# A change to a kernel

A Trainium2 kernel in raw Bass. Each change is traced through the code before it is run; then its result is given, and at the end why.

## The inputs

From the reference program:

~~~python
D_MODEL = 2048
BATCH = 1
SEQ = 256
DEPTH = 1
EPS = 1e-6
Q_BLOCK = 128
NEG = -1e30
MLA_HEADS = 8
MLA_Q_RANK = 512
MLA_KV_RANK = 256
MLA_NOPE = 128
MLA_ROPE = 64
MLA_V = 128
ROPE_THETA = 10000.0
NSA_HEADS = 16
NSA_KV_GROUPS = 2
NSA_HPG = NSA_HEADS // NSA_KV_GROUPS
NSA_DK = 64
NSA_DV = 64
CMP_LEN = 32
CMP_STRIDE = 16
CMP_HIDDEN = 256
SEL_LEN = 64
SEL_TOPK = 16
WINDOW = 512
FORCE_BONUS = 1e4
NSA_KV_WIDTH = NSA_KV_GROUPS * (NSA_DK + NSA_DV)
MIX_WIDTH = MLA_HEADS * MLA_V + NSA_HEADS * NSA_DV
MLP_HIDDEN = 4 * D_MODEL
IN_SIZES = (MLA_Q_RANK, MLA_KV_RANK, MLA_ROPE, NSA_HEADS * NSA_DK,
            NSA_KV_WIDTH, NSA_KV_WIDTH, NSA_KV_WIDTH, 3 * NSA_HEADS)
IN_WIDTH = sum(IN_SIZES)
kernel_name = "hybrid_mla_nsa_block"
_drawn_inputs = setup_inputs
def setup_inputs(seed: int = 0) -> dict:
    key = jax.random.key(seed)
    ks = jax.random.split(key, 24)
    f32 = jnp.float32
    def w(k, shape, fan_in):
        return jax.random.normal(k, shape, f32) * (fan_in ** -0.5)
    def gain(k, shape):
        return 1.0 + 0.02 * jax.random.normal(k, shape, f32)
    L = DEPTH
    return {
        "x": jax.random.normal(ks[0], (BATCH, SEQ, D_MODEL), f32),
        "positions": jnp.broadcast_to(jnp.arange(SEQ, dtype=jnp.int32), (BATCH, SEQ)),
        "attn_norm_w": gain(ks[1], (L, D_MODEL)),
        "w_in": w(ks[2], (L, D_MODEL, IN_WIDTH), D_MODEL),
        "mla_q_norm_w": gain(ks[3], (L, MLA_Q_RANK)),
        "mla_w_uq": w(ks[4], (L, MLA_Q_RANK, MLA_HEADS * (MLA_NOPE + MLA_ROPE)), MLA_Q_RANK),
        "mla_kv_norm_w": gain(ks[5], (L, MLA_KV_RANK)),
        "mla_w_ukv": w(ks[6], (L, MLA_KV_RANK, MLA_HEADS * (MLA_NOPE + MLA_V)), MLA_KV_RANK),
        "cmp_pos_k": 0.1 * jax.random.normal(ks[7], (L, CMP_LEN, NSA_DK), f32),
        "cmp_pos_v": 0.1 * jax.random.normal(ks[8], (L, CMP_LEN, NSA_DV), f32),
        "cmp_w1_k": w(ks[9], (L, CMP_LEN * NSA_DK, CMP_HIDDEN), CMP_LEN * NSA_DK),
        "cmp_w2_k": w(ks[10], (L, CMP_HIDDEN, NSA_DK), CMP_HIDDEN),
        "cmp_w1_v": w(ks[11], (L, CMP_LEN * NSA_DV, CMP_HIDDEN), CMP_LEN * NSA_DV),
        "cmp_w2_v": w(ks[12], (L, CMP_HIDDEN, NSA_DV), CMP_HIDDEN),
        "mla_out_norm_w": gain(ks[13], (L, MLA_HEADS * MLA_V)),
        "nsa_out_norm_w": gain(ks[14], (L, NSA_HEADS * NSA_DV)),
        "w_o": w(ks[15], (L, MIX_WIDTH, D_MODEL), MIX_WIDTH),
        "mlp_norm_w": gain(ks[16], (L, D_MODEL)),
        "w_up": w(ks[17], (L, D_MODEL, MLP_HIDDEN), D_MODEL),
        "w_down": w(ks[18], (L, MLP_HIDDEN, D_MODEL), MLP_HIDDEN),
        "final_norm_w": gain(ks[19], (D_MODEL,)),
    }
def setup_inputs(seed=0):
    import zlib
    import numpy as np
    out = dict(_drawn_inputs(seed))
    spreads = {}
    factors = {'mla_q_norm_w': 5.986,
     'mla_kv_norm_w': 3.747,
     'cmp_pos_k': 8.0,
     'mla_out_norm_w': 5.162,
     'nsa_out_norm_w': 5.519,
     'mlp_norm_w': 3.818,
     'final_norm_w': 2.929}
    for name, (base, spread) in spreads.items():
        noise = np.random.default_rng([zlib.crc32(name.encode()), seed]).standard_normal(out[name].shape)
        drawn = base * np.exp(spread * noise) if base else spread * noise
        out[name] = __import__('jax').numpy.asarray(drawn.astype(out[name].dtype))
    for name, factor in factors.items():
        out[name] = (out[name] * factor).astype(out[name].dtype)
    return out
~~~

## The kernel

This version passes the check below. Parts that the changes do not touch are left out, as marked.

~~~python
from contextlib import ExitStack
import numpy as np
import concourse.bass as bass
from concourse import mybir
F32 = mybir.dt.float32
F32R = mybir.dt.float32r
I32 = mybir.dt.int32
ALU = mybir.AluOpType
ACT = mybir.ActivationFunctionType
AX = mybir.AxisListType
P = 128
T, D = 256, 2048
TT = T // P
KT = D // P
EPS = 1e-6
# ... lines 16 to 44 left out
G = 8
GC = 16
# ... lines 47 to 101 left out
def build(nc, a, out):
    with ExitStack() as ctx:
# ... lines 104 to 109 left out
        X_AT = (nc.sbuf_base + 31) // 32 * 32
# ... lines 111 to 140 left out
        ident, wcols, ones, r1, r1q, rc, rm, rn, ssq, root_w, A_AT = seq(
            F_AT, ("ident", [P, P], F32), ("wcols", [P, NPRM], F32), ("ones", [P, 1], F32), ("r1", [P, TT], F32),
            ("r1q", [P, TT], F32), ("rc", [P, 4], F32), ("rm", [P, TT], F32), ("rn", [P, TT], F32),
            ("ssq", [P, 16], F32), ("root_w", [P, 4], F32))
# ... lines 145 to 177 left out
        x_sb, _ = seq(C_END, ("x_sb", [P, TT, D], F32))
        h_sb, e = seq(Q_AT, ("h_sb", [P, TT, D], F32))
        assert e <= R_AT
        sink2, e = seq(C_END, ("sink2", [P, D], F32))
        assert e <= Q_AT
        acc, hid, e = seq(A_AT, ("acc", [P, TT, D], F32), ("hid", [P, 8, T], F32))
        assert e <= M_AT, (e, M_AT)
        fw, hidZ, e = seq(X_AT, ("fw", [P, D], F32), ("hidZ", [P, 2, 8, T], F32R))
        assert e <= Y_AT
        ps = ctx.enter_context(nc.psum_tensor("ps", [P, 8, 512], F32))
        flat = ps[:, :, :].rearrange("p b n -> p (b n)")
        def bank(b, n=512, p0=0, p1=P):
            return ps[p0:p1, b, 0:n]
        def pairs(ap):
            return ap.rearrange("p (k t) -> p k t", k=2)
        def sems(*names):
            return [ctx.enter_context(nc.semaphore(n)) for n in names]
        x_in = sems("x_in0", "x_in1", "x_in2", "x_in3")
        x_first, = sems("x_first")
        raw_in = sems(*[f"raw_in{n}" for n in range(RAW)])
        prm0_in, prm_in, cst_in, w2_in, h_in, fw_in, stored = sems("prm0_in", "prm_in", "cst_in", "w2_in", "h_in", "fw_in", "stored")
        hi_done, half_hi, lo_done, w_used, w_half = sems("hi_done", "half_hi", "lo_done", "w_used", "w_half")
        first_done, head_in, head_hi, head_lo = sems("first_done", "head_in", "head_hi", "head_lo")
        next_in, = sems("next_in")
        act_free, dve_free = sems("act_free", "dve_free")
        pool_c, dve_c = sems("pool_c", "dve_c")
        consts, warm, tables, prm_t, wcols_ok = sems("consts", "warm", "tables", "prm_t", "wcols_ok")
        xt_t, xt_hi, xt_lo, ct_t, ct_hi, ct_lo = sems("xt_t", "xt_hi", "xt_lo", "ct_t", "ct_hi", "ct_lo")
        ssq_ok, rs_ok, ang_ok, sin_ok = sems("ssq_ok", "rs_ok", "ang_ok", "sin_ok")
        c_norm, kpe_ok, qpe_out, qpr_ok, qn_out, kn_out, v_out = sems(
            "c_norm", "kpe_ok", "qpe_out", "qpr_ok", "qn_out", "kn_out", "v_out")
        kv_t, kv_out, qp_t, qp_out, blk_f, blk_hi, blk_ok = sems(
            "kv_t", "kv_out", "qp_t", "qp_out", "blk_f", "blk_hi", "blk_ok")
        v_zero, v_pad, half_ok = sems("v_zero", "v_pad", "half_ok")
        qn_lo, kh_ok, kn_lo, kp_lo, qs_hi, qs_lo = sems("qn_lo", "kh_ok", "kn_lo", "kp_lo", "qs_hi", "qs_lo")
        kd_ok, gexp, gate_ok, q_in, q_hi, q_lo, k_hi, rbc_ok, rr_t, rr_ok = sems(
            "kd_ok", "gexp", "gate_ok", "q_in", "q_hi", "q_lo", "k_hi", "rbc_ok", "rr_t", "rr_ok")
        g_sq, g_in, g_th, g_ok, g_t, g_turned, k_t, k_ok = sems(
            "g_sq", "g_in", "g_th", "g_ok", "g_t", "g_turned", "k_t", "k_ok")
        cs_t, cs_in, cs_sub, cs_exp, pc_ok, cb_ok = sems("cs_t", "cs_in", "cs_sub", "cs_exp", "pc_ok", "cb_ok")
        bias_ok, score_t, score_m, exp_ok, prob_ok, pt_t, pt_out, o_t = sems(
            "bias_ok", "score_t", "score_m", "exp_ok", "prob_ok", "pt_t", "pt_out", "o_t")
        y_out, y_sq, y_hi, y_lo, sq_sum, ysum_t, ysum_ok, yr_ok, guessed = sems(
            "y_out", "y_sq", "y_hi", "y_lo", "sq_sum", "ysum_t", "ysum_ok", "yr_ok", "guessed")
# ... lines 222 to 228 stand in the diff
        ukv = a["mla_w_ukv"][0].rearrange("(k p) (h e) -> p k h e", p=P, e=NOPE + MV)
        wo = a["w_o"][0].rearrange("(k p) n -> p k n", p=P)
        up = a["w_up"][0].rearrange("(k p) (g m n) -> p k g m n", p=P, g=G, m=2)
        dn = a["w_down"][0].rearrange("(g k p) n -> p g k n", p=P, g=G)
        cw1 = [a[n][0].rearrange("(k p) n -> p k n", p=P) for n in ("cmp_w1_k", "cmp_w1_v")]
        def chunk(c):
# ... lines 235 to 262 left out
        LOOP0 = MLP0 + 8
        assert raw_slot(LOOP0) == 0 and split_slot(LOOP0) == 0
        def loads(c):
            return sum(len(chunk(k)[0]) for k in range(c % RAW, c + 1, RAW))
        LOADS0 = [loads(LOOP0 - RAW + s) for s in range(RAW)]
        x_rows = a["x"][0].rearrange("(t p) d -> t p d", p=P)
        o_rows = out[0].rearrange("(t p) d -> t p d", p=P)
# ... lines 270 to 276 left out
        def _(sp):
            sp.dma_start(prm0[:, :], a["attn_norm_w"][0].rearrange("(r p) -> r p", p=P)).then_inc(prm0_in, 16)
            def load_x(q):
                for t in range(TT):
                    part = slice(512 * q if q else 256, 512 * q + 512)
                    sp.dma_start(x_sb[:, t, part], x_rows[t][:, part]).then_inc(x_in[q], 16)
            for c in range(LOOP0):
                if c >= RAW:
                    sp.wait_ge(lo_done, c - RAW + 1)
                src, (b, w) = chunk(c)
                dst = raw[:, raw_slot(c), 0:b * w].rearrange("p (b w) -> p b w", b=b)
                if c < 2:
                    for k, landed in enumerate(((head_in, next_in)[c], raw_in[raw_slot(c)])):
                        sp.dma_start(dst[:, k, :], src[0][:, k, :]).then_inc(landed, 16)
                elif len(src) == 1:
                    sp.dma_start(dst, src[0]).then_inc(raw_in[raw_slot(c)], 16)
                else:
                    for k, piece in enumerate(src):
                        sp.dma_start(dst[:, k, :].rearrange("p (h e) -> p h e", h=piece.shape[1]), piece)\
# ... lines 296 to 298 left out
                if c == RAW - 1:
                    for src, row, n in TABLE:
                        sp.dma_start(prm[row - KT:row - KT + n, :], src).then_inc(prm_in, 16)
                    sp.dma_start(posi[:, :], a["positions"].rearrange("b (t p) -> p (b t)", p=P),
                                  allow_slow_non_contiguous=True).then_inc(cst_in, 16)
                    sp.dma_start(invf[:, :], a["inv_freq"].rearrange("(o d) -> o d", o=1).broadcast_to((P, HALF))).then_inc(cst_in, 16)
                    for twice in range(2):
                        sp.dma_start(w2k[:, :, twice, :], a["cmp_w2_k"][0].rearrange("(k p) n -> p k n", p=P)).then_inc(w2_in, 16)
                    sp.dma_start(w2v[:, :, :], a["cmp_w2_v"][0].rearrange("(k p) n -> p k n", p=P)).then_inc(w2_in, 16)
                if c == WO_M + 4:
                    sp.wait_ge(y_lo, MH)
                    for t in range(TT):
                        sp.dma_start(h_sb[:, t, :], x_rows[t]).then_inc(h_in, 16)
            with sp.Fori(1, G) as g:
                for j in range(GC):
                    sp.wait_ge(lo_done, LOOP0 - GC + j - RAW + 1 + GC * g)
# ... lines 315 to 321 left out
                    sp.dma_start(dst, src).then_inc(raw_in[j % RAW], 16)
            for j in range(8):
                k, n = 2 * (j % 4), j // 4
                sp.wait_ge(lo_done, LOOP0 + GC * (G - 1) + j - RAW + 1)
                sp.dma_start(raw[:, j % RAW, :].rearrange("p (a n) -> p a n", a=2),
                             dn[:, G - 1, k:k + 2, 1024 * n:1024 * n + 1024]).then_inc(raw_in[j % RAW], 16)
            sp.wait_ge(w_used, LOOP0 + GC * (G - 1))
# ... lines 329 to 340 stand in the diff
        def _(pool):
            chain = [0]
            def link(ins):
                chain[0] += 1
                ins.then_inc(pool_c, 1)
                pool.wait_ge(pool_c, chain[0])
# ... lines 347 to 356 left out
            link(pool.tensor_tensor(dist[:, :], dist[:, :], mask[:, :], ALU.add))
# ... lines 358 to 361 left out
            pool.tensor_tensor(cdist[:, :, :], cdist[:, :, :], cm, ALU.add).then_inc(tables, 1)
            pool.wait_ge(tables, 1)
            def improve(y, square, w):
                for _ in range(3):
                    link(pool.tensor_tensor(w, y, y, ALU.mult))
                    link(pool.tensor_tensor(w, w, square, ALU.mult))
                    link(pool.tensor_scalar(w, w, -0.5, 1.5, ALU.mult, ALU.add))
                    link(pool.tensor_tensor(y, y, w, ALU.mult))
            pool.wait_ge(guessed, 1)
            improve(r1[:, :], ssq[:, 0:2], root_w[:, 0:2])
            pool.tensor_scalar(r1q[:, :], r1[:, :], -NSA_SCALE, None, ALU.mult).then_inc(rs_ok, 1)
            pool.wait_ge(guessed, 2)
            improve(rc[:, :], ssq[:, 2:6], root_w[:, :])
            pool.tensor_copy(root_w[:, :], rc[:, :]).then_inc(rs_ok, 1)
            def rotate(src, dst, heads, t):
# ... lines 377 to 385 left out
                return pool.tensor_tensor(y[:, :, 1, :], u, v, ALU.add)
# ... lines 387 to 392 left out
            for i, off in enumerate((0, 128, 64, 192, 256, 384, 512, 640)):
# ... lines 394 to 401 left out
            def sum_squares(u):
# ... lines 403 to 407 left out
                else:
                    pool.wait_ge(sq_sum, u)
                    pool.tensor_tensor(s, s, sq[:, u % 2, :], ALU.add).then_inc(sq_sum, 1)
            def root_of_sums(part, dst):
                pool.wait_ge(guessed, 3 + part)
                improve(dst, ssq[:, 6 + 2 * part:8 + 2 * part], root_w[:, 0:2])
# ... lines 414 to 435 left out
                        sum_squares(u)
                if i == LASTSTEP[MH] + LAG + 2:
                    root_of_sums(0, rm[:, :])
            pool.wait_ge(lo_done, MLP0 + 4)
            pool.memset(acc[:, :, :], 0.0).then_inc(acc0, 1)
            pool.wait_ge(fw_in, 16)
# ... lines 442 to 452 stand in the diff
        def sums_ready(eng, t, group, last):
            if t == 0:
                eng.wait_ge(first_done, group + 1)
            else:
                eng.wait_ge(w_used, last + 1)
        @block.scalar
        def _(act):
# ... lines 460 to 473 left out
            def split_hi_loop(j, g):
                act.wait_ge(raw_in[j % RAW], 16 * (LOADS0[j % RAW] + j // RAW + 1 - GC // RAW) + 16 * (GC // RAW) * g)
                act.wait_ge(w_used, LOOP0 + j - GC - SPLIT + 1 + GC * g)
                act.activation(w_hi[:, j % SPLIT, :], raw[:, j % RAW, :], ACT.Copy).then_inc(hi_done, 1)
            def x_hi(k):
                act.wait_ge(xt_t, k + 1)
                act.activation(xT[:, 0, k, :], bank(4 + k % 4, T), ACT.Copy, scale=wcols[:, k:k + 1]).then_inc(xt_hi, 1)
            def c_hi(k):
                act.wait_ge(ct_t, k + 1)
                act.activation(cT[:, 0, k, :], bank(k % 4, T), ACT.Copy,
                               scale=wcols[:, PRM["c"] + k:PRM["c"] + k + 1]).then_inc(ct_hi, 1)
            def head_split_hi(c, b):
                act.wait_ge(raw_in[raw_slot(c)] if b else (head_in, next_in)[c], 16)
                part = slice(CW * b, CW * b + CW)
# ... lines 488 to 493 left out
            for c in range(2, 8):
# ... lines 495 to 497 left out
                if c in (5, 6):
# ... lines 499 to 504 left out
                    act.activation(sink[:, :], x_sb[:, t, :], ACT.Square, accum_out=ssq[:, t:t + 1]).then_inc(ssq_ok, 1)
# ... lines 506 to 510 left out
            for t in range(TT):
                sums_ready(act, t, 0, B_IN - 1)
                act.activation(c_sb[:, t, :], flat[:, 1024 * t:1024 * t + CW], ACT.Copy, scale=r1[:, t:t + 1]).then_inc(act_free, 1)
            n = 2
            for t in range(TT):
                act.wait_ge(act_free, t + 1)
                for i, (lo, hi) in enumerate(((0, QR), (QR, QR + KVR))):
                    act.wait_ge(ssq_ok, n)
                    n += 1
                    act.activation(sink[:, lo:hi], c_sb[:, t, lo:hi], ACT.Square,
                                   accum_out=ssq[:, 2 + 2 * i + t:3 + 2 * i + t]).then_inc(ssq_ok, 1)
# ... lines 522 to 530 left out
            for t in range(TT):
                sums_ready(act, t, 1, UQ_PE - 1)
                act.activation(kv_sb[:, t, :], flat[:, 2048 + 1024 * t:2048 + 1024 * t + BW], ACT.Copy,
                               scale=r1[:, t:t + 1]).then_inc(act_free, 1)
# ... lines 535 to 539 left out
            for t in range(TT):
                act.activation(qpe[:, t, :], bank(t), ACT.Copy, scale=-MLA_SCALE).then_inc(qpe_out, 1)
# ... lines 542 to 555 left out
            for j in range(4):
                act.activation(knT[:, 2 * j:2 * j + 2, :], pairs(bank(j)), ACT.Copy).then_inc(kn_out, 1)
# ... lines 558 to 560 left out
            def slot(i):
                j = i - LAG
                if 0 <= j < len(STEPS):
# ... lines 564 to 567 left out
                    act.activation(probT[0:r, j % 2, 0:w], bank(6, w, 0, r), ACT.Copy).then_inc(pt_out, 1)
                j = i - LAG - 1
                if j >= 0 and LASTSTEP[STEPS[j][1]] == j:
# ... lines 571 to 577 left out
                    act.activation(ysb[:, u % 2, :], bank(7, T), ACT.Copy).then_inc(y_out, 1)
# ... lines 579 to 593 left out
            for kind, i in PLAN:
# ... lines 595 to 598 left out
                elif kind == "keys":
                    act.wait_ge(kv_t, i + 3)
                    act.activation(k2h[:, 2 * i:2 * i + 2, :], pairs(bank(i)), ACT.Copy).then_inc(k_hi, 1)
                elif kind == "rope":
                    act.wait_ge(qp_t, i + 1)
                    for e in range(2):
                        r = slice(64 * e, 64 * e + 64)
                        m = act.activation(qs[r, 2 * i:2 * i + 2, e, :], pairs(bank(2 + i, 512, 64 * e, 64 * e + 64)), ACT.Copy)
# ... lines 607 to 611 left out
                elif i == "rotary_k":
                    act.wait_ge(qp_t, 3)
                    act.activation(kpT[:, :], bank(6, T), ACT.Copy).then_inc(qp_out, 1)
# ... lines 615 to 619 left out
                elif i == "norm_n":
                    act.activation(rc[:, 3:4], ones[:, :], ACT.Sqrt).then_inc(sqrt_table, 1)
                    act.wait_ge(ysum_ok, 2)
                    act.activation(rn[:, :], ssq[:, 8:10], ACT.Sqrt).then_inc(root_n, 1)
# ... lines 624 to 629 left out
                elif kind == "c":
                    act.wait_ge(q_in, i + 1)
                    high, full = queries(i)
                    for e in range(2):
                        r = slice(64 * e, 64 * e + 64)
                        act.activation(high[r, e, :, :], full[r, :, :], ACT.Copy).then_inc(q_hi, 1)
            def turned_hi(k):
                act.wait_ge(ht_t, k + 1)
                act.activation(xT[:, 0, k, :], bank(4 + k % 4, T), ACT.Copy,
# ... lines 639 to 648 left out
            def hidden_hi(pair, n, before):
                act.wait_ge(hid_ok, n)
                act.wait_ge(w_used, before)
                act.activation(hidT[:, 0, 2 * pair:2 * pair + 2, :], hid[:, 2 * pair:2 * pair + 2, :], ACT.Copy).then_inc(hd_hi, 1)
            for c in range(MLP0 + 1, LOOP0):
# ... lines 654 to 656 left out
                        turned_hi(k)
                if c in (MLP0 + 3, MLP0 + 4):
                    t = c - MLP0 - 3
                    act.wait_ge(ssq_ok, 6 + t)
                    act.activation(sink2[:, :], h_sb[:, t, :], ACT.Square, accum_out=ssq[:, 10 + t:11 + t]).then_inc(ssq_ok, 1)
                if c == MLP0 + 5:
# ... lines 663 to 675 stand in the diff
                        for pair in (2 * j - 26, 2 * j - 25):
                            last_hidden_hi(pair)
            def last_hidden_hi(pair):
                act.wait_ge(hid_ok, 2 * G - 1 + pair // 2)
                act.wait_ge(w_used, LOOP0 - GC + 12 + GC * (G - 1))
                act.activation(hidZ[:, 0, 2 * pair:2 * pair + 2, :], hid[:, 2 * pair:2 * pair + 2, :], ACT.Copy).then_inc(hd_hi, 1)
            with act.Fori(1, G - 1) as g:
                group_hi(g, False)
            group_hi(G - 1, True)
            def square_sum(t, c0, c1, into, n):
# ... lines 686 to 692 stand in the diff
            for t in range(TT):
                act.wait_ge(added, t + 1)
                square_sum(t, 0, 1024, 12 + 2 * t, t)
            def square_root(t, last, before):
                act.wait_ge(fsq, before)
                act.wait_ge(rest_ok, t + 1)
                act.activation(rm[:, t:t + 1], ssq[:, last:last + 1], ACT.Sqrt, scale=1.0 / D, bias=ssq[:, 12 + 2 * t:13 + 2 * t])\
                    .then_inc(sqrt_ok, 1)
            act.wait_ge(last_in, 1)
            square_sum(0, 1024, D, 13, 2)
            square_root(0, 13, 3)
            act.wait_ge(root0, 1)
            act.wait_ge(weighted, 1)
            act.activation(h_sb[:, 0, 0:1024], h_sb[:, 0, 0:1024], ACT.Copy, scale=rc[:, 0:1]).then_inc(normed0, 1)
# ... lines 707 to 714 stand in the diff
                part = slice(512 * q, 512 * q + 512)
                act.activation(h_sb[:, 1, part], h_sb[:, 1, part], ACT.Copy, scale=rc[:, 1:2]).then_inc(normed0, 1)
            act.wait_ge(normed0, 3)
            act.dma_start(o_rows[1][:, 512:1024], h_sb[:, 1, 512:1024]).then_inc(stored, 16)
        @block.vector
        def _(dve):
            chain = [0]
            def link(ins):
                chain[0] += 1
                ins.then_inc(dve_c, 1)
                dve.wait_ge(dve_c, chain[0])
            def low(dst, src, high, scale=None):
                if scale is None:
                    return dve.tensor_tensor(dst, src, high.bitcast(F32), ALU.subtract)
                return dve.scalar_tensor_tensor(out=dst, in0=src, scalar=scale, in1=high.bitcast(F32), op0=ALU.mult, op1=ALU.subtract)
# ... lines 730 to 738 left out
            def split_lo_loop(j, g):
                dve.wait_ge(hi_done, LOOP0 - GC + j + 1 + GC * g)
                low(w_lo[:, j % SPLIT, :], raw[:, j % RAW, :], w_hi[:, j % SPLIT, :]).then_inc(lo_done, 1)
            def guess(y, square):
                yi = y.bitcast(I32)
                link(dve.tensor_scalar(yi, square.bitcast(I32), 1, None, ALU.logical_shift_right))
                return dve.tensor_scalar(yi, yi, -1.0, float(0x5F3759DF), ALU.mult, ALU.add)
            def x_lo(k):
                dve.wait_ge(xt_hi, k + 1)
                low(xT[:, 1, k, :], bank(4 + k % 4, T), xT[:, 0, k, :], wcols[:, k:k + 1]).then_inc(xt_lo, 1)
            def c_lo(k):
                dve.wait_ge(ct_hi, k + 1)
                low(cT[:, 1, k, :], bank(k % 4, T), cT[:, 0, k, :], wcols[:, PRM["c"] + k:PRM["c"] + k + 1]).then_inc(ct_lo, 1)
            dve.wait_ge(prm_t, 1)
            dve.tensor_copy(wcols[:, 0:KT], bank(7, KT)).then_inc(wcols_ok, 1)
            dve.wait_ge(wcols_ok, 1)
            for c in range(2):
                for b in range(2):
                    x_lo(2 * c + b)
                    dve.wait_ge(hi_done if b else head_hi, c + 1)
                    part = slice(CW * b, CW * b + CW)
                    low(w_lo[:, split_slot(c), part], raw[:, raw_slot(c), part], w_hi[:, split_slot(c), part])\
                        .then_inc(lo_done if b else head_lo, 1)
            for c in range(2, 8):
# ... lines 763 to 765 left out
                if c == 7:
                    dve.wait_ge(ssq_ok, 2)
                    link(dve.tensor_scalar(ssq[:, 0:2], ssq[:, 0:2], 1.0 / D, EPS, ALU.mult, ALU.add))
                    guess(r1[:, :], ssq[:, 0:2]).then_inc(guessed, 1)
# ... lines 770 to 776 left out
            dve.tensor_copy(wcols[:, KT:NPRM], bank(4, NPRM - KT)).then_inc(wcols_ok, 1)
            dve.wait_ge(wcols_ok, 2)
            for v, quarter in ((0, 0.0), (1, 0.25)):
                m = dve.tensor_scalar(angk[:, v, :], angs[:, v, :], 1.0 / TWO_PI, quarter, ALU.mult, ALU.add)
            link(m)
            link(dve.tensor_scalar(angk[:, :, :], angk[:, :, :], MAGIC, None, ALU.add))
            link(dve.tensor_scalar(angk[:, :, :], angk[:, :, :], -MAGIC, None, ALU.add))
            split_lo(8)
            for c in (C1, C2, C3):
                link(dve.scalar_tensor_tensor(out=angs[:, :, :], in0=angk[:, :, :], scalar=-c, in1=angs[:, :, :],
                                              op0=ALU.mult, op1=ALU.add))
            link(dve.tensor_scalar(angs[:, 1, :], angs[:, 1, :], float(np.pi / 2), None, ALU.add))
# ... lines 789 to 791 left out
            link(dve.tensor_scalar(ssq[:, 2:4], ssq[:, 2:4], 1.0 / QR, EPS, ALU.mult, ALU.add))
            link(dve.tensor_scalar(ssq[:, 4:6], ssq[:, 4:6], 1.0 / KVR, EPS, ALU.mult, ALU.add))
            guess(rc[:, :], ssq[:, 2:6]).then_inc(guessed, 1)
# ... lines 795 to 819 left out
            def query_low(j):
                dve.wait_ge(qn_out, j + 1)
                low(qnL[:, 2 * j:2 * j + 2, :], pairs(bank(2 + j)), qh[:, 2 * j:2 * j + 2, :], -MLA_SCALE).then_inc(qn_lo, 1)
# ... lines 823 to 841 left out
            dve.tensor_copy(v_sb[:, 0, :], flat[:, 2048:3072]).then_inc(v_out, 1)
# ... lines 843 to 845 left out
            def piece_in(p, b):
# ... lines 847 to 851 left out
                dve.tensor_tensor(rows, part[:, :, 0, 0:NC], rows, ALU.add).then_inc(cs_in, 1)
# ... lines 853 to 902 left out
            def mean_square(part, dst):
# ... lines 904 to 906 left out
                dve.tensor_scalar(square, sums, 1.0 / (MH * MV), EPS, ALU.mult, ALU.add).then_inc(ysum_ok, 1)
# ... lines 908 to 917 left out
                dve.scalar_tensor_tensor(out=y, in0=w, scalar=1.5, in1=y, op0=ALU.add, op1=ALU.mult).then_inc(yr_ok, 1)
            def add_attention(part, n, t, group, last):
# ... lines 920 to 926 left out
                dve.scalar_tensor_tensor(out=o, in0=flat[:, 1024 * t:1024 * t + 1024], scalar=r[:, t:t + 1], in1=o,
                                         op0=ALU.mult, op1=ALU.add).then_inc(dve_free, 1)
            def scale_queries(part):
# ... lines 930 to 932 left out
                dve.tensor_tensor(queries(part)[1], pairs(bank(part)), rrow[:, :].unsqueeze(1).broadcast_to((P, 2, T)), ALU.mult).then_inc(q_in, 1)
            for kind, i in PLAN:
# ... lines 935 to 938 left out
                elif kind == "keys":
                    dve.wait_ge(k_hi, i + 1)
                    low(k2l[:, 2 * i:2 * i + 2, :], pairs(bank(i)), k2h[:, 2 * i:2 * i + 2, :]).then_inc(kv_out, 1)
# ... lines 942 to 954 left out
                elif i == "project":
# ... lines 956 to 960 left out
                    dve.tensor_reduce(of_half, ident[0:2 * NC, 0:2 * NC].rearrange("p (e n) -> p e n", e=2), AX.X, ALU.add).then_inc(half_ok, 1)
# ... lines 962 to 966 left out
                elif i == "values":
                    dve.tensor_copy(v_sb[:, 1, :], flat[:, 3072:4096]).then_inc(v_out, 1)
                elif kind == "rope":
                    dve.wait_ge(qs_hi, i + 1)
                    for e in range(2):
                        r, other = slice(64 * e, 64 * e + 64), slice(64 - 64 * e, 128 - 64 * e)
                        m = low(qs[other, 2 * i:2 * i + 2, e, :], pairs(bank(2 + i, 512, 64 * e, 64 * e + 64)), qs[r, 2 * i:2 * i + 2, e, :])
# ... lines 974 to 977 left out
                elif i == "rotary_k":
                    dve.wait_ge(qp_out, 1)
                    low(kpl[:, :], bank(6, T), kpT[:, :]).then_inc(kp_lo, 1)
                elif i == "rows":
                    dve.wait_ge(rr_t, 1)
                    dve.tensor_copy(rrow[:, :], bank(7, T)).then_inc(rr_ok, 1)
# ... lines 984 to 987 left out
                elif kind == "c":
                    if i < 2:
                        scale_queries(i)
                    high, full = queries(i)
                    for e in range(2):
                        r, other = slice(64 * e, 64 * e + 64), slice(64 - 64 * e, 128 - 64 * e)
                        dve.wait_ge(q_hi, 2 * i + e + 1)
                        low(high[other, e, :, :], full[r, :, :], high[r, e, :, :]).then_inc(q_lo, 1)
# ... lines 996 to 1000 left out
            def turned_lo(k):
                dve.wait_ge(ht_hi, k + 1)
                low(xT[:, 1, k, :], bank(4 + k % 4, T), xT[:, 0, k, :], wcols[:, PRM["mlp"] + k:PRM["mlp"] + k + 1]).then_inc(ht_lo, 1)
# ... lines 1004 to 1010 left out
            def hidden_lo(pair, done):
                dve.wait_ge(hd_hi, done + 1)
                low(hidT[:, 1, 2 * pair:2 * pair + 2, :], hid[:, 2 * pair:2 * pair + 2, :], hidT[:, 0, 2 * pair:2 * pair + 2, :])\
                    .then_inc(hd_lo, 1)
            def add_down(n, group, last, before):
                for t in range(TT):
                    sums_ready(dve, t, group, last)
                    dve.wait_ge(dve_free, before + 2 * n + t + 1)
                    o = acc[:, t, 1024 * n:1024 * n + 1024]
                    c0 = 2048 + 1024 * t
                    dve.tensor_tensor(o, flat[:, c0:c0 + 1024], o, ALU.add).then_inc(dve_free, 1)
            def add_up(half, b, n, late=False):
                dve.wait_ge(up_half, n)
                o = hid[:, 4 * half:4 * half + 4, :]
                m = dve.tensor_tensor(o, ps[:, b:b + 4, T:2 * T], o, ALU.add)
# ... lines 1026 to 1031 left out
                dve.scalar_tensor_tensor(out=o, in0=o, scalar=0.0, in1=o, op0=ALU.max, op1=ALU.mult).then_inc(hid_ok, 1)
            for c in range(MLP0 + 1, LOOP0):
                split_lo(c)
                if c <= MLP0 + 2:
                    for k in range(4 * (c - MLP0) + 4, 4 * (c - MLP0) + 8):
                        turned_lo(k)
# ... lines 1038 to 1052 stand in the diff
                    if j == 9:
                        add_down(0, 5 + 2 * g, LOOP0 - GC + 7 + GC * g, 4 * g)
# ... lines 1055 to 1061 stand in the diff
                    .then_inc(hd_lo, 1)
            with dve.Fori(1, G - 1) as g:
                group_lo(g, False)
            group_lo(G - 1, True)
            END = LOOP0 + GC * (G - 1)
            def last_down(n, group, last):
                for t in range(TT):
                    sums_ready(dve, t, group, last)
                    o = h_sb[:, t, 1024 * n:1024 * n + 1024]
# ... lines 1071 to 1077 stand in the diff
                                         op0=ALU.mult, op1=ALU.add).then_inc(merged, 1)
                split_lo_loop(2 + t, G)
            for j in range(4, 6):
                split_lo_loop(j, G)
            dve.wait_ge(merged, TT)
            last_down(0, 7 + 2 * (G - 1), END + 3)
            split_lo_loop(6, G)
            dve.wait_ge(hi_done, END + 8)
            low(w_end[:, 1, :], raw[:, 7 % RAW, :], w_end[:, 0, :]).then_inc(lo_done, 1)
            def last_add(t, c0, c1):
                o = h_sb[:, t, c0:c1]
                b0 = 2048 + 1024 * t - 1024
                dve.scalar_tensor_tensor(out=o, in0=flat[:, b0 + c0:b0 + c1], scalar=r1[:, t:t + 1], in1=o,
                                         op0=ALU.mult, op1=ALU.add).then_inc(last_in, 1)
            def root(t, part, rest, done):
                y, w, minus, mean = rc[:, t:t + 1], rc[:, 2 + t:3 + t], root_w[:, t:t + 1], root_w[:, 2 + t:3 + t]
                link(dve.scalar_tensor_tensor(out=mean, in0=part, scalar=1.0 / D, in1=rest, op0=ALU.mult, op1=ALU.add))
                link(dve.tensor_scalar(minus, mean, -0.5, None, ALU.mult))
                dve.wait_ge(sqrt_ok, t + 1)
                link(dve.reciprocal(y, rm[:, t:t + 1]))
                link(dve.scalar_tensor_tensor(out=w, in0=y, scalar=minus, in1=y, op0=ALU.mult, op1=ALU.mult))
                dve.scalar_tensor_tensor(out=y, in0=w, scalar=1.5, in1=y, op0=ALU.add, op1=ALU.mult).then_inc(done, 1)
            def last_norm(t, c0, c1):
                o = h_sb[:, t, c0:c1]
                dve.scalar_tensor_tensor(out=o, in0=o, scalar=rc[:, t:t + 1], in1=fw[:, c0:c1],
# ... lines 1103 to 1108 stand in the diff
            dve.wait_ge(fsq, 3)
# ... lines 1110 to 1130 stand in the diff
                blocks, width = shape
                cols = [(n, min(width, n + 512)) for n in range(0, width, 512)]
                for outer in range(TT if by_tile else blocks):
                    for inner in range(blocks if by_tile else TT):
                        b, t = (inner, outer) if by_tile else (outer, inner)
                        if only not in (None, TT * b + t):
# ... lines 1137 to 1140 left out
                        for n0, n1 in cols:
                            o = flat[:, base[t] + n0:base[t] + n1]
                            w = slice(b * width + n0, b * width + n1)
                            pe.matmul(o, stationary(0, b, t), w_hi[:, slot, w], start=first, stop=False)
                            pe.matmul(o, stationary(0, b, t), w_lo[:, slot, w], start=False, stop=False)
                        for n0, n1 in cols:
                            o = flat[:, base[t] + n0:base[t] + n1]
                            m = pe.matmul(o, stationary(1, b, t), w_hi[:, slot, b * width + n0:b * width + n1], start=False, stop=last)
# ... lines 1149 to 1154 left out
            LOW, HIGH = (0, 1024), (2048, 3072)
# ... lines 1156 to 1183 left out
            def keep_warm(n):
                for _ in range(n):
                    pe.transpose(bank(3, P), ident[:, :], ident[:, :])
            pe.wait_ge(consts, 1)
            keep_warm(4)
            pe.wait_ge(prm0_in, 16)
            pe.transpose(bank(7, KT), prm0[:, :], ident[0:KT, 0:KT]).then_inc(prm_t, 1)
# ... lines 1191 to 1197 stand in the diff
                        m = pe.matmul(flat[:, LOW[t] + n0:LOW[t] + n1], of_x(part, 2 * c + b, t),
                                      w_part[:, split_slot(c), CW * b + n0:CW * b + n1],
                                      start=c == 0 and b == 0 and part == 0 and w_part is w_hi, stop=False)
                return m
            for c in range(2):
                for b in range(2):
# ... lines 1204 to 1214 left out
            for c in range(1, 8):
# ... lines 1216 to 1221 left out
                if c == 6:
                    pe.wait_ge(xt_lo, KT)
                    pe.wait_ge(prm_in, 16 * len(TABLE))
                    pe.transpose(bank(4, NPRM - KT), prm[:, :], ident[0:NPRM - KT, 0:NPRM - KT]).then_inc(prm_t, 1)
            pe.wait_ge(wcols_ok, 2)
            for c in range(8):
                stream(B_IN + c, of_x, 2 * c, HIGH, c == 0, c == 7)
# ... lines 1229 to 1235 left out
            def heads(c, banks, nheads, k0, nk):
                pe.wait_ge(lo_done, c + 1)
                width = chunk(c)[1][1]
                s = split_slot(c)
                for h in range(nheads):
                    o = ps[:, banks[h // 2], T * (h % 2):T * (h % 2) + T]
                    for b in range(nk):
                        w = slice(b * width + P * h, b * width + P * h + P)
# ... lines 1244 to 1249 left out
            for b in range(4):
                for t in range(TT):
                    o = bank(t)
                    w = slice(512 * b, 512 * b + 512)
# ... lines 1254 to 1482 left out
            def turn_h(k):
                if k >= 4:
                    pe.wait_ge(ht_lo, k - 3)
                for t in range(TT):
                    m = pe.transpose(ps[:, 4 + k % 4, P * t:P * t + P], h_sb[:, t, P * k:P * k + P], ident[:, :])
# ... lines 1488 to 1497 left out
            def stream_loop(j, g, tiles, k0, base, start, stop, free=None):
                pe.wait_ge(lo_done, LOOP0 - GC + j + 1 + GC * g)
# ... lines 1500 to 1523 left out
            with pe.Fori(1, G) as g:
                for j in range(GC):
# ... lines 1526 to 1529 left out
                    if j // 4 % 2 == 0:
                        pe.wait_ge(lo_done, LOOP0 - GC + j + 1 + GC * g)
                        up_products(j % SPLIT, 4 * (j % 4), 0, j % 4 == 0, j % 4 == 3)
                    else:
# ... lines 1534 to 1538 left out
                        stream_loop(j, g, of_hidden, 2 * (j % 4), HIGH, j % 4 == 0, j % 4 == 3, lambda t: pe.wait_ge(dve_free, before + t))
            def of_last(part, k, t):
                return hidZ[:, part, k, P * t:P * t + P]
            for j in range(4):
                if j == 0:
                    pe.wait_ge(up_ok, 2 * G - 1)
                pe.wait_ge(hd_lo, 4 * G - 3 + j)
# ... lines 1546 to 1569 stand in the diff
        "nsa_out_norm_w", "w_o", "mlp_norm_w", "w_up", "w_down", "final_norm_w"]
def kernel(**inputs):
    import concourse.bacc as bacc
    from concourse.bass_utils import run_bass_kernel_spmd
    nc = bacc.Bacc("TRN2", target_bir_lowering=False, num_devices=1)
    freq = (1.0 / (np.float32(10000.0) ** (np.arange(0, ROPE, 2, dtype=np.float32) / np.float32(ROPE)))).astype(np.float32)
# ... lines 1576 to 1580 left out
    out = nc.dram_tensor("out", (1, T, D), F32, kind="ExternalOutput").ap()
# ... lines 1582 to 1584 left out
~~~

## The check

Each version is built for the chip and then run in the instruction-level simulator with its race detector on. The run must end, and the outputs must be finite and agree with the reference within bounds. A version can fail by a data race, a semaphore race, a deadlock, NaN or inf, wrong values, a read of memory that it has not written, or a refusal by the build. The simulator fills memory that was never written with NaN and refuses most reads of bytes that still belong to an earlier tile.

## Change 1, to the kernel above

~~~diff
--- before.py
+++ after.py
@@ -222,7 +222,7 @@
         up_half, up_ok, up_high, hid_ok, acc0, merged, added, weighted, normed0, normed1, fsq, root_ok = sems(
             "up_half", "up_ok", "up_high", "hid_ok", "acc0", "merged", "added", "weighted", "normed0", "normed1", "fsq", "root_ok")
         ht_t, ht_hi, ht_lo, hd_hi, hd_lo = sems("ht_t", "ht_hi", "ht_lo", "hd_hi", "hd_lo")
-        last_t, last_in, last_w, root0, root1 = sems("last_t", "last_in", "last_w", "root0", "root1")
+        last_t, last_in, weighted0, root0, root1 = sems("last_t", "last_in", "weighted0", "root0", "root1")
         rest_ok, sqrt_ok, sqrt_table, root_n = sems("rest_ok", "sqrt_ok", "sqrt_table", "root_n")
         win = a["w_in"][0].rearrange("(k p) n -> p k n", p=P)
         uq = a["mla_w_uq"][0].rearrange("(k p) (h e) -> p k h e", p=P, e=NOPE + ROPE)
@@ -329,12 +329,11 @@
             sp.dma_start(fw[:, :], a["final_norm_w"].rearrange("(o d) -> o d", o=1).broadcast_to((P, D))).then_inc(fw_in, 16)
             sp.wait_ge(normed0, 1)
             sp.dma_start(o_rows[0][:, 0:1024], h_sb[:, 0, 0:1024]).then_inc(stored, 16)
-            sp.wait_ge(last_w, 1)
             sp.wait_ge(normed1, 1)
-            sp.dma_start(o_rows[0][:, 1024:D], h_sb[:, 0, 1024:D]).then_inc(stored, 16)
-            for q, (done, count) in enumerate(((normed0, 2), (normed1, 2), (normed1, 3))):
+            sp.dma_start(o_rows[0][:, 1024:D], acc[:, 0, 1024:D]).then_inc(stored, 16)
+            for q, (done, count) in enumerate(((normed1, 2), (normed0, 2), (normed1, 3))):
                 sp.wait_ge(done, count)
-                part = (slice(0, 512), slice(1024, 1536), slice(1536, D))[q]
+                part = (slice(1024, 1280), slice(0, 512), slice(1280, D))[q]
                 sp.dma_start(o_rows[1][:, part], h_sb[:, 1, part]).then_inc(stored, 16)
             sp.wait_ge(stored, 16 * 6)
         @block.gpsimd
@@ -442,11 +441,6 @@
             for t in range(TT):
                 pool.wait_ge(fsq, t + 1)
                 pool.tensor_tensor(h_sb[:, t, 0:1024], h_sb[:, t, 0:1024], fw[:, 0:1024], ALU.mult).then_inc(weighted, 1)
-            third = h_sb[:, 0, 1024:1536]
-            pool.wait_ge(fsq, 3)
-            link(pool.tensor_tensor(third, third, fw[:, 1024:1536], ALU.mult))
-            pool.wait_ge(root0, 1)
-            pool.tensor_scalar(third, third, rc[:, 0:1], None, ALU.mult).then_inc(last_w, 1)
         def queries(part):
             high = (q2a, q2b)[part // 2][:, :, 2 * (part % 2):2 * (part % 2) + 2, :]
             return high, qfa[:, :, :] if part < 2 else qfb[:, part % 2, :, :]
@@ -663,13 +657,17 @@
                     act.wait_ge(acc0, 1)
                     move_up(0, 0, MLP0 + 3, None)
             split_hi_loop(0, 1)
+            split_hi_loop(1, 1)
             move_up(1, 4, LOOP0 - 1, None)
             def group_hi(g, last):
-                for j in range(1, GC + 1):
-                    split_hi_loop(j, g) if j < GC else split_hi_loop(0, g + 1)
-                    if j <= 2:
-                        for pair in (2 * j - 2, 2 * j - 1):
-                            hidden_hi(pair, 2 * g - 2 + j, LOOP0 - GC + GC * g)
+                for j in range(2, GC + 2):
+                    if j == 2:
+                        for pair in (0, 1):
+                            hidden_hi(pair, 2 * g - 1, LOOP0 - GC + GC * g)
+                    split_hi_loop(j, g) if j < GC else split_hi_loop(j - GC, g + 1)
+                    if j == 2:
+                        for pair in (2, 3):
+                            hidden_hi(pair, 2 * g, LOOP0 - GC + GC * g)
                     if j in (5, 13):
                         move_up(j // 8, 0, LOOP0 - GC + j - 2 + GC * g, 4 * g)
                     if last and j in (13, 14):
@@ -686,7 +684,7 @@
                 if n:
                     act.wait_ge(fsq, n)
                 act.activation(sink2[:, 0:c1 - c0], h_sb[:, t, c0:c1], ACT.Square, accum_out=ssq[:, into:into + 1]).then_inc(fsq, 1)
-            for j in range(1, 7):
+            for j in range(2, 7):
                 split_hi_loop(j, G)
             act.wait_ge(raw_in[7 % RAW], 16 * (LOADS0[7 % RAW] + 7 // RAW + 1 - GC // RAW) + 16 * (GC // RAW) * G)
             act.activation(w_end[:, 0, :], raw[:, 7 % RAW, :], ACT.Copy).then_inc(hi_done, 1)
@@ -707,8 +705,10 @@
             act.wait_ge(last_in, 2)
             square_sum(1, 1024, 1536, 15, 3)
             act.wait_ge(last_in, 3)
-            square_sum(1, 1536, D, 10, 4)
-            square_root(1, 10, 5)
+            square_sum(1, 1536, 1792, 10, 4)
+            act.wait_ge(last_in, 4)
+            square_sum(1, 1792, D, 11, 5)
+            square_root(1, 11, 6)
             act.wait_ge(root1, 1)
             act.wait_ge(weighted, 2)
             for q in range(2):
@@ -1038,15 +1038,19 @@
                 if c == MLP0 + 5:
                     add_up(0, 0, 1)
             split_lo_loop(0, 1)
+            split_lo_loop(1, 1)
             dve.wait_ge(ssq_ok, 8)
             link(dve.tensor_scalar(r1q[:, :], ssq[:, 10:12], 1.0 / D, EPS, ALU.mult, ALU.add))
             link(dve.reciprocal(r1[:, :], r1q[:, :]))
             add_up(1, 4, 2)
             def group_lo(g, last):
-                for j in range(1, GC + 1):
-                    split_lo_loop(j, g) if j < GC else split_lo_loop(0, g + 1)
-                    if j <= 2:
-                        for pair in (2 * j - 2, 2 * j - 1):
+                for j in range(2, GC + 2):
+                    if j == 2:
+                        for pair in (0, 1):
+                            hidden_lo(pair, 4 * g - 4 + pair)
+                    split_lo_loop(j, g) if j < GC else split_lo_loop(j - GC, g + 1)
+                    if j == 2:
+                        for pair in (2, 3):
                             hidden_lo(pair, 4 * g - 4 + pair)
                     if j in (5, 13):
                         add_up(j // 8, 0, 2 * g + 1 + j // 8, late=True)
@@ -1055,7 +1059,8 @@
                     if last and j in (13, 14):
                         for pair in (2 * j - 26, 2 * j - 25):
                             last_hidden_lo(pair)
-                add_down(1, 6 + 2 * g, LOOP0 - GC + 15 + GC * g, 4 * g)
+                    if j == GC:
+                        add_down(1, 6 + 2 * g, LOOP0 - GC + 15 + GC * g, 4 * g)
             def last_hidden_lo(pair):
                 dve.wait_ge(hd_hi, 4 * G - 3 + pair)
                 low(hidZ[:, 1, 2 * pair:2 * pair + 2, :], hid[:, 2 * pair:2 * pair + 2, :], hidZ[:, 0, 2 * pair:2 * pair + 2, :])\
@@ -1071,7 +1076,6 @@
                     c0 = 2048 * n + 1024 * t
                     dve.scalar_tensor_tensor(out=o, in0=flat[:, c0:c0 + 1024], scalar=r1[:, t:t + 1], in1=o,
                                              op0=ALU.mult, op1=ALU.add).then_inc(added, 1)
-            split_lo_loop(1, G)
             dve.wait_ge(dve_free, 4 * G + 4)
             for t in range(TT):
                 dve.scalar_tensor_tensor(out=h_sb[:, t, :], in0=acc[:, t, :], scalar=r1[:, t:t + 1], in1=h_sb[:, t, :],
@@ -1103,6 +1107,9 @@
                                          op0=ALU.mult, op1=ALU.mult).then_inc(normed1, 1)
             dve.wait_ge(first_done, 8 + 2 * (G - 1) + 1)
             last_add(0, 1024, D)
+            dve.wait_ge(fw_in, 16)
+            dve.wait_ge(last_in, 1)
+            dve.tensor_tensor(acc[:, 0, 1024:D], h_sb[:, 0, 1024:D], fw[:, 1024:D], ALU.mult).then_inc(weighted0, 1)
             dve.wait_ge(fsq, 2)
             dve.tensor_scalar(ssq[:, 12:13], ssq[:, 12:13], 1.0 / D, EPS, ALU.mult, ALU.add).then_inc(rest_ok, 1)
             dve.wait_ge(rest_ok, 1)
@@ -1110,21 +1117,26 @@
             root(0, ssq[:, 13:14], ssq[:, 12:13], root0)
             dve.wait_ge(last_t, 1)
             last_add(1, 1024, 1536)
-            dve.wait_ge(fw_in, 16)
             dve.wait_ge(root0, 1)
+            dve.wait_ge(weighted0, 1)
+            dve.tensor_scalar(acc[:, 0, 1024:D], acc[:, 0, 1024:D], rc[:, 0:1], None, ALU.mult).then_inc(normed1, 1)
+            link(dve.tensor_scalar(ssq[:, 14:15], ssq[:, 14:15], 1.0 / D, EPS, ALU.mult, ALU.add))
             dve.wait_ge(last_t, 2)
-            last_add(1, 1536, D)
-            link(dve.tensor_scalar(ssq[:, 14:15], ssq[:, 14:15], 1.0 / D, EPS, ALU.mult, ALU.add))
-            last_norm(0, 1536, D)
+            last_add(1, 1536, 1792)
+            dve.wait_ge(last_t, 3)
+            last_add(1, 1792, D)
             dve.wait_ge(fsq, 4)
-            dve.scalar_tensor_tensor(out=ssq[:, 14:15], in0=ssq[:, 15:16], scalar=1.0 / D, in1=ssq[:, 14:15],
+            link(dve.scalar_tensor_tensor(out=ssq[:, 14:15], in0=ssq[:, 15:16], scalar=1.0 / D, in1=ssq[:, 14:15],
+                                          op0=ALU.mult, op1=ALU.add))
+            dve.wait_ge(fsq, 5)
+            dve.scalar_tensor_tensor(out=ssq[:, 14:15], in0=ssq[:, 10:11], scalar=1.0 / D, in1=ssq[:, 14:15],
                                      op0=ALU.mult, op1=ALU.add).then_inc(rest_ok, 1)
             dve.wait_ge(rest_ok, 2)
-            dve.wait_ge(fsq, 5)
-            root(1, ssq[:, 10:11], ssq[:, 14:15], root1)
+            dve.wait_ge(fsq, 6)
+            root(1, ssq[:, 11:12], ssq[:, 14:15], root1)
             dve.wait_ge(root1, 1)
-            last_norm(1, 1024, 1536)
-            last_norm(1, 1536, D)
+            last_norm(1, 1024, 1280)
+            last_norm(1, 1280, D)
         @block.tensor
         def _(pe):
             def products(slot, shape, stationary, base, start, stop, free=None, only=None, freed=False, by_tile=False):
@@ -1191,7 +1203,7 @@
             keep_warm(4)
             for k in range(2):
                 turn_x(k)
-            keep_warm(8)
+            keep_warm(5)
             def head_products(c, b, part, w_part):
                 for t in range(TT):
                     for n0, n1 in ((0, 512), (512, CW)):
@@ -1546,24 +1558,24 @@
                 stream_loop(j, G, of_last, 2 * j, LOW, j == 0, j == 3)
             for j in range(4, 6):
                 stream_loop(j, G, of_last, 2 * (j - 4), HIGH, j == 4, False, lambda t: pe.wait_ge(dve_free, 3 + t + 4 * G))
-            def last_block(t, j, n0):
+            def last_block(t, j, n0, width=512):
                 high, low = (w_hi[:, j % SPLIT, :], w_lo[:, j % SPLIT, :]) if j == 6 else (w_end[:, 0, :], w_end[:, 1, :])
                 for b in range(2):
                     k = 2 * (j - 4) + b
-                    o = flat[:, HIGH[t] + n0:HIGH[t] + n0 + 512]
-                    w = slice(1024 * b + n0, 1024 * b + n0 + 512)
+                    o = flat[:, HIGH[t] + n0:HIGH[t] + n0 + width]
+                    w = slice(1024 * b + n0, 1024 * b + n0 + width)
                     pe.matmul(o, of_last(0, k, t), high[:, w], start=False, stop=False)
                     pe.matmul(o, of_last(0, k, t), low[:, w], start=False, stop=False)
-                    m = pe.matmul(o, of_last(1, k, t), high[:, w], start=False, stop=j == 7 and b == 1)
+                    m = pe.matmul(o, of_last(1, k, t), high[:, w], start=False, stop=j == 7 and b == 1 and n0 + width in (512, 1024))
                 return m
             for j in (6, 7):
                 pe.wait_ge(lo_done, LOOP0 - GC + j + 1 + GC * G)
                 for n0 in (0, 512):
                     m = last_block(0, j, n0)
             m.then_inc(first_done, 1)
-            for n0 in (0, 512):
+            for n0, width in ((0, 512), (512, 256), (768, 256)):
                 for j in (6, 7):
-                    m = last_block(1, j, n0)
+                    m = last_block(1, j, n0, width)
                 m.then_inc(last_t, 1)
 _INS = ["x", "positions", "attn_norm_w", "w_in", "mla_q_norm_w", "mla_w_uq", "mla_kv_norm_w", "mla_w_ukv",
         "cmp_pos_k", "cmp_pos_v", "cmp_w1_k", "cmp_w2_k", "cmp_w1_v", "cmp_w2_v", "mla_out_norm_w",
~~~

### Trace

1. The diff, hunk by hunk.
 - Semaphores: `last_w` becomes `weighted0`.
 - SP: row tile 0's right half is stored from `acc[:, 0, 1024:D]` on `normed1` 1. Row tile 1 goes out as 1024:1280, 0:512, 1280:D.
 - Pool: the block on `third` goes, with its waits on `fsq` 3 and `root0`.
 - ACT loop: `split_hi_loop(1, 1)` moves before the loop, and `group_hi` runs j = 2..17.
 - ACT tail: the split range starts at 2, and `square_sum` of tile 1 is cut in three, into `ssq` columns 15, 10, 11.
 - DVE loop: the same rotation, with `add_down(1, ...)` at j == GC. The trailing `split_lo_loop(1, G)` goes.
 - DVE tail: the product with `fw` goes into `acc`, `weighted0` and `normed1` are raised, and there are three `last_add` calls for tile 1.
 - PE: `keep_warm(5)`. `last_block` takes a width, and the last blocks are (0,512), (512,256), (768,256).

2. Do the stores still add up? SP issues tile 0 left, tile 0 right and three parts of tile 1; ACT issues 512:1024. That is six, matching `16 * 6`. The columns of tile 1 are 0:512, 512:1024, 1024:1280, 1280:2048, with no gap. `normed1` is 1 after the scaling of `acc`, 2 after `last_norm(1, 1024, 1280)` and 3 after `last_norm(1, 1280, D)`. `normed0` 2 is ACT's q = 0 part. Every wait names the right producer.

3. Is `acc[:, 0, 1024:D]` free when it is reused? Its last printed reader is the merge `in0=acc[:, t, :]`, which increments `merged`, and `dve.wait_ge(merged, TT)` precedes. Pool's memset and the `add_down` writes come before the merge. `fw` and `hidZ` are laid from `X_AT`, not `A_AT`. The placement of `w_end` is left out, so nothing is concluded about it.
 The new product waits `fw_in` 16 and `last_in` 1, so both inputs are written. ACT's Square of the same `h_sb` columns is only a second reader. The scaling waits `root0` and `weighted0`, both met earlier on DVE. All operands are SBUF fp32 on 128 partitions.

4. Does the removed Pool block take a needed order away? Its output in `h_sb[:, 0, 1024:1536]` is no longer stored, and DVE no longer normalises 1536:D there. The `last_w` wait in SP goes with it. The first two Pool multiplications keep `fsq` 1 and 2. This closes.

5. Does the ACT rotation change the order? Old sequence per group: split 1, hidden (0,1), split 2, hidden (2,3), split 3, ..., split 15, split 0 of g+1. New: hidden (0,1), split 2, hidden (2,3), ..., split 15, split 0 of g+1, split 1 of g+1. Flattened, it is the same except at the start. The `hid_ok` counts are 2g-1 and 2g in both. For g = 1, `hidden_hi` asks 1 and 2; for g = 7, 13 and 14. At the end j = 17 performs split 1 of G, so `range(2, 7)` continues correctly.
 At the start split 1 now precedes `move_up(1, 4, LOOP0 - 1, None)`. It waits `w_used` LOOP0 + 1 - 16 - SPLIT + 1 + 16 = LOOP0 + 2 - SPLIT. With at least two split slots that is at most LOOP0, thus chunks up to LOOP0 - 1, which `move_up` itself needs. The values of SPLIT and RAW are left out. No cycle appears.

6. Does DVE follow? Old: split 0 of g+1, then `add_down(1, ...)`, then split 1. New: at j = 16 split 0, then `add_down(1, ...)`, then at j = 17 split 1. The order is the same, last group included. At the start `split_lo_loop(1, 1)` waits `hi_done` LOOP0 + 2 before `add_up(1, 4, 2)`; ACT produces it without that `add_up`. Closed.

7. Do the sums of squares of tile 1 agree? `fsq`: 1, 2 from the left halves, 3 from tile 0 right, 4 into column 15, 5 into 10, 6 into 11. ACT waits `last_in` 2, 3, 4, one per `last_add`. DVE adds column 15 after `fsq` 4 and column 10 after `fsq` 5, with a `link` between. `rest_ok` 2 releases ACT's bias `ssq[:, 14:15]`, and column 11 is the rest at `fsq` 6. The root waits `sqrt_ok` 2. The earlier use of `ssq[:, 10:12]` ended at the `r1q` line. `last_norm` overwrites `h_sb` only after `fsq` 6, past ACT's reads. Values and semaphores hold.

8. Which PSUM banks do the last PE blocks use? `HIGH` is (2048, 3072), so tile 1 starts at flat column 3072.
 - (0, 512): 3072:3584, bank 6, `last_t` 1.
 - (512, 256): 3584:3840, the first half of bank 7, `last_t` 2.
 - (768, 256): 3840:4096, the second half of the same bank 7, `last_t` 3.
 Each block is 2 chunks x 2 k x 3 = 12 matmuls. None has `start`, so no written-bits are cleared. For n0 = 512, n0 + width is 768, so `stop` stays False; it comes only at 1024.

9. Who reads bank 7 and when? `last_add(1, 1536, 1792)` has b0 = 2048, so it reads `flat[:, 3584:3840]`, bank 7, all 128 partitions, after `dve.wait_ge(last_t, 2)`. PE waits for nothing between raising `last_t` 2 and the 12 matmuls on 3840:4096.
 Does any line hold those matmuls back until DVE has read? The printed loop is `for n0, width in ...` with `last_block` and `then_inc` only. DVE's `last_in` 3 is awaited by ACT, not by PE. Nothing orders the DVE read and these PE writes.

10. Is that harmful, since the bytes are disjoint? The Trainium skill's page on PSUM says the collision is by bank and 32-partition quadrant, disjoint columns included: a TensorE write and a VectorE read there raise an error and spoil the read. Both accesses cover all four quadrants. The old blocks were 512 wide, so `last_t` 1 freed bank 6 while PE wrote bank 7, and `last_t` 2 came after all writes. The split at 256 breaks that separation.

11. Can timing keep them apart? After `last_t` 1, DVE does the add of 512 columns, the scaling of 1024 columns of `acc` and a small `link`, during roughly one block of PE work. It then meets `last_t` 2 about as PE begins the last 12 matmuls. Overlap is likely, and in any schedule no wait excludes it. The read at `last_t` 2 is also in the middle of an open group, which the same page allows on hardware when synchronised.

12. `keep_warm(5)` only issues fewer transposes into bank 3, and no semaphore counts them.

13. Weighing: the loop rotation, the counts and the `acc` reuse close. The one fault found is the unordered DVE read of bank 7 at 3584:3840 against PE writes at 3840:4096, a PSUM bank conflict. The doubt is whether the detector works by bank or by bytes; by bytes the version would pass. The forecast is a data race through the bank.

Verdict before the run: it fails with a data race (chance of passing: 36 in 100).

### Result

The version failed with a data race.

~~~text
PsumBankConflict: PSUM bank conflict (core 0): DVE READ(ps) and the earlier PE WRITE(ps) both use PSUM bank 7, partitions 0-31, and nothing orders them: the earlier instruction is PE instruction #5633 and engine DVE is only synchronized with PE instructions through #5621.
Prior Instruction I-6605 :  PE Matmult out=[dt.float32@ps_set+3840:[[4096, 128], [1, 256]]] in=[dt.float32r@w_end_68_set+1792:[[4096, 128], [1, 256]], dt.float32r@hidZ_140_set+3968:[[4096, 128], [1, 128]]] start_tensor_calc=False stop_tensor_calc=True tile_size=(128, 128) tile_position=(0, 0)  update:S[last_t]++1
Current Instruction I-3067 : DVE TensorScalarPtr wait:S[last_t]>=2 out=[dt.float32@h_sb_135_set+3584:[[4096, 128], [1, 256]]] in=[dt.float32@ps_set+3584:[[4096, 128], [1, 256]], dt.float32@r1_78_set+1:[[2, 128], [1, 1]], dt.float32@h_sb_135_set+3584:[[4096, 128], [1, 256]]] op0=AluOpType.mult reverse0=False op1=AluOpType.add reverse1=False apply_transpose=False is_tensor_scalar_addr=False is_scalar_tensor_tensor=True is_tensor_tensor_scan=False negate_second_output=False  update:S[last_in]++1
~~~

## Trying a fix

Step 9 found it: the current instruction is `last_add(1, 1536, 1792)` reading `ps` at 3584 behind `last_t` 2, and PE #5633, the final matmul on 3840, shares bank 7. DVE must wait for `last_t` 3; PE then needs no stall.

~~~diff
--- before.py
+++ after.py
@@ -1122,7 +1122,6 @@
             dve.tensor_scalar(acc[:, 0, 1024:D], acc[:, 0, 1024:D], rc[:, 0:1], None, ALU.mult).then_inc(normed1, 1)
             link(dve.tensor_scalar(ssq[:, 14:15], ssq[:, 14:15], 1.0 / D, EPS, ALU.mult, ALU.add))
-            dve.wait_ge(last_t, 2)
+            dve.wait_ge(last_t, 3)
             last_add(1, 1536, 1792)
-            dve.wait_ge(last_t, 3)
             last_add(1, 1792, D)
             dve.wait_ge(fsq, 4)
~~~

`last_t` 3 is raised by PE's last matmul, so both reads of bank 7 follow every write to it, including the one with `stop`. The read at `last_t` 1 uses bank 6 alone. PE waits for no result of these adds, so no cycle arises, and `last_in` still reaches 3 and 4. The remaining risk is in code after the old stopping point: the `fsq` 6 chain, or a left-out overlap with `acc`. Both look sound. Chance of passing: 90 in 100.

The patched version passed the check.

The run confirms that waiting for `last_t` 3 cures the fault; it was not run on a chip. The patch gives up the overlap of the 3584:3840 add with the last 12 matmuls; the separate adds and squares stay, at their `last_in` and `fsq` counts. Of the two risks that the forecast puts "in code after the old stopping point", the `fsq` 6 chain does lie there, since its squares wait for `last_in` 3 and 4. For `acc` only the store can: both DVE writes to `acc` precede the failing add. No other printed place needs mending.

## Why change 1 failed

The deciding rule is that engines must be kept apart by PSUM bank and quadrant, even at disjoint columns; it is in the Trainium skill's PSUM page and in the message. Before the change both blocks were 512 wide: `last_t` 1 released bank 6 while PE wrote bank 7, and `last_t` 2 came after the last matmul. Whether the two accesses overlap in time on a chip was not run.

The trace in hindsight. The forecast before the first run was right. Steps 8 to 10 decided it and hold. The 12 matmuls per block in step 8 agree with the message's 5633 - 5621 = 12.

Step 5's "Flattened, it is the same except at the start" holds, the tail included: the old last group ended with `split_hi_loop(0, g + 1)` and the old `range(1, 7)` went on with split 1 of G, which the new code issues at j = 17, in the same place.

Step 11's "Overlap is likely" is a guess on timing. Step 5 left SPLIT and RAW open, and step 3 the placement of `w_end`; the patched version passed with all three as they are. The result settles step 13's doubt: for two engines in PSUM the detector works by bank and quadrant, not by bytes.

To carry over. When a PSUM output block is cut so that two pieces fall in one 2 KiB bank and share a 32-partition quadrant, check that no other engine is released to read or write the first piece while TensorE still writes the second, even though their columns are disjoint.
